# A change to a kernel

A Trainium2 kernel in Tile. Each change is traced through the code before it is run; then its result is given, and at the end why.

## The inputs

From the reference program:

~~~python
D_MODEL = 1024
BATCH = 1
SEQ = 1024
DEPTH = 1
MEM_LEN = 256
MIX_WIDTH = D_MODEL // 2
N_BRANCH = 4
GDN_HEADS = 4
GDN_HEAD_DIM = MIX_WIDTH // GDN_HEADS
GDN_CHUNK = 64
GDN_CONV = 4
S5_GROUP = 16
S5_GROUPS = MIX_WIDTH // S5_GROUP
S5_STATE = 64
LRU_BLOCKS = 8
LRU_BLOCK = MIX_WIDTH // LRU_BLOCKS
LRU_CONV = 4
LRU_C = 8.0
SC_CONV = 3
XA_HEADS = 4
XA_HEAD_DIM = D_MODEL // XA_HEADS
D_FF = 128 * ((8 * D_MODEL // 3 + 127) // 128)
FFN_CONV = 3
EPS = 1e-6
IN_SIZES = (3 * MIX_WIDTH, MIX_WIDTH, 2 * GDN_HEADS, 2 * GDN_HEADS, MIX_WIDTH, MIX_WIDTH, MIX_WIDTH,
            MIX_WIDTH, MIX_WIDTH, MIX_WIDTH, N_BRANCH * D_MODEL)
IN_WIDTH = sum(IN_SIZES)
kernel_name = "hybrid_parallel_gated_bidir_encoder"
~~~

The reference program's inputs, by name, type and shape:

~~~text
x: float32 [1, 1024, 1024]
mem: float32 [1, 256, 1024]
mix_norm: float32 [1, 1024]
w_in: float32 [1, 1024, 9232]
gdn_conv: float32 [1, 4, 1536]
gdn_a_log: float32 [1, 2, 4]
gdn_dt_bias: float32 [1, 2, 4]
gdn_out_norm: float32 [1, 128]
s5_lambda_re: float32 [1, 2, 32, 64]
s5_lambda_im: float32 [1, 2, 32, 64]
s5_log_step: float32 [1, 2, 32]
s5_b_re: float32 [1, 2, 32, 64, 16]
s5_b_im: float32 [1, 2, 32, 64, 16]
s5_c_re: float32 [1, 2, 32, 16, 64]
s5_c_im: float32 [1, 2, 32, 16, 64]
s5_d: float32 [1, 512]
s5_glu_w: float32 [1, 512, 512]
s5_glu_b: float32 [1, 512]
lru_conv_w: float32 [1, 4, 512]
lru_conv_b: float32 [1, 512]
lru_gate_a_w: float32 [1, 2, 8, 64, 64]
lru_gate_a_b: float32 [1, 2, 512]
lru_gate_x_w: float32 [1, 2, 8, 64, 64]
lru_gate_x_b: float32 [1, 2, 512]
lru_lambda: float32 [1, 2, 512]
sc_conv: float32 [1, 3, 512]
w_branch: float32 [1, 4, 512, 1024]
w_mix_out: float32 [1, 1024, 1024]
xa_norm: float32 [1, 1024]
xa_mem_norm: float32 [1, 1024]
xa_w_q: float32 [1, 1024, 1024]
xa_w_kv: float32 [1, 1024, 2048]
xa_w_o: float32 [1, 1024, 1024]
ffn_norm: float32 [1, 1024]
ffn_w_up: float32 [1, 1024, 5632]
ffn_conv_w: float32 [1, 3, 5632]
ffn_conv_b: float32 [1, 5632]
ffn_w_down: float32 [1, 2816, 1024]
final_norm: float32 [1024]
~~~

## The kernel

This version passes the check below. Parts that the changes do not touch are left out, as marked.

~~~python
import math
from contextlib import ExitStack
from functools import partial
import numpy as np
import concourse.bass as bass
import concourse.tile as tile
from concourse import mybir
from concourse._compat import with_exitstack
F32 = mybir.dt.float32
F32R = mybir.dt.float32r
AF = mybir.ActivationFunctionType
ALU = mybir.AluOpType
AX = mybir.AxisListType
PSUM = bass.MemoryType.PSUM
DRAM = bass.MemoryType.DRAM
P = 128
S = 1024
D = 1024
KD = 8
NFF = 22
EPS = 1e-6
ADD, SUB, MUL, MAX, MIN = ALU.add, ALU.subtract, ALU.mult, ALU.max, ALU.min
_VEC = [("mixn", 8), ("xan", 8), ("xamn", 8), ("ffnn", 8), ("finn", 8), ("gon", 1), ("gconv", 48), ("lconv", 16),
        ("lconvb", 4), ("sconv", 12), ("fconv", 132), ("fconvb", 44), ("glub", 4), ("lab", 8), ("lxb", 8),
        ("llam", 8), ("alog", 8), ("dtb", 8), ("s5d", 32), ("lre", 32), ("lim", 32), ("lst", 32)]
_OFF, NV = {}, 0
# ... lines 27 to 29 left out
_CST = [("ident", 128), ("trif", 128), ("trib", 128), ("ntrif", 128), ("ntrib", 128), ("negf", 128), ("negb", 128),
        ("off", 256), ("ma", 64), ("i32", 32), ("half", 2)]
_COF, NC_ = {}, 0
# ... lines 33 to 35 left out
def _consts():
    r = np.arange(P)
    m, c = r[:, None], r[None, :]
    o = {"ident": m == c, "trif": m <= c, "trib": m >= c}
    o = {k: v.astype(np.float32) for k, v in o.items()}
    o["ntrif"], o["ntrib"] = -o["trif"], -o["trib"]
# ... lines 42 to 44 left out
    for d in range(2):
        a, b = (m, c) if d == 0 else (c, m)
        off.append((a // 64 == b // 64) & (a // 32 % 2 == 1) & (b // 32 % 2 == 0))
    o["off"] = np.concatenate(off, 1)
# ... lines 49 to 53 left out
def _blocks(w):
    k, n = w.shape
    return w.reshape(k // P, P, n // P, P).transpose(2, 1, 0, 3)
def _layout(i):
# ... lines 58 to 62 left out
    v = {
        "mixn": cols(f("mix_norm")[0]), "xan": cols(f("xa_norm")[0]), "xamn": cols(f("xa_mem_norm")[0]),
        "ffnn": cols(f("ffn_norm")[0]), "finn": cols(f("final_norm")), "gon": f("gdn_out_norm")[0][:, None],
        "gconv": taps(f("gdn_conv")[0]), "lconv": taps(f("lru_conv_w")[0]), "lconvb": cols(f("lru_conv_b")[0]),
        "sconv": taps(f("sc_conv")[0]), "fconv": taps(f("ffn_conv_w")[0]), "fconvb": cols(f("ffn_conv_b")[0]),
        "glub": cols(f("s5_glu_b")[0]), "lab": cols(f("lru_gate_a_b")[0]), "lxb": cols(f("lru_gate_x_b")[0]),
        "llam": cols(f("lru_lambda")[0]), "alog": rep(f("gdn_a_log")[0]), "dtb": rep(f("gdn_dt_bias")[0]),
        "s5d": np.tile(f("s5_d")[0].reshape(32, 16).T, (8, 1)), "lre": dp(f("s5_lambda_re")[0]),
# ... lines 71 to 83 left out
    sc = lambda n: f(n)[0].transpose(0, 3, 1, 2).reshape(P, 512)
    rows = lambda x: x.reshape(-1, 8, P).transpose(2, 1, 0)
    a = {
        "x": rows(f("x")[0]), "mem": rows(f("mem")[0]), "vec": np.concatenate([v[n] for n, _ in _VEC], 1),
        "cst": _consts(), "wi": _blocks(wm), "wba": w[:, 2048:2064].reshape(8, P, 16).transpose(1, 0, 2),
        "s5p": np.stack([sb("s5_b_re"), sb("s5_b_im"), sc("s5_c_re"), sc("s5_c_im")], 1),
# ... lines 90 to 96 left out
class _K:
    def __init__(self, ctx, tc, a):
        self.tc, self.nc, self.a = tc, tc.nc, a
        nc = self.nc
        pool = lambda **k: ctx.enter_context(tc.tile_pool(**k))
# ... lines 102 to 106 left out
        self.vec = self.const.tile([P, NV], F32, name="vec")
        nc.sync.dma_start(self.vec, a["vec"])
        self.cst = {}
        self.ident = self.const.tile([P, P], F32, name="ident")
        nc.sync.dma_start(self.ident, a["cst"][:, 0:P])
        self.ones = self.const.tile([P, P], F32, name="ones")
        nc.vector.memset(self.ones, 1.0)
        self.mhalf = self.const.tile([P, 8], F32, name="mhalf")
        nc.vector.memset(self.mhalf, -0.5)
        self.th = self.dram.tile([32, P, S], F32, name="thd")
        self.yd = self.dram.tile([4, 4, P, S], F32, name="yd")
        self.lo = "pool"
    def v(self, name, i=0, n=1):
        o = _OFF[name] + i
        return self.vec[:, o:o + n]
    def split(self, hi, lo, src, eng=None):
        self.nc.scalar.activation(hi, src, AF.Copy)
        e = self.nc.gpsimd if (eng or self.lo) == "pool" else self.nc.vector
        e.tensor_tensor(lo, src, hi.bitcast(F32), SUB)
    def weights(self, src, kt=8, pool=None, step=4):
        pool = pool or self.wp
        def part(k, n):
            raw = pool.tile([P, step, P], F32, name="wr")[:, :n]
            wh = pool.tile([P, step, P], F32R, name="wh")[:, :n]
            wl = pool.tile([P, step, P], F32R, name="wl")[:, :n]
            self.nc.sync.dma_start(raw, src[:, k:k + n])
            self.split(wh, wl, raw)
            return wh, wl
        return [(lambda k=k: part(k, min(step, kt - k))) for k in range(0, kt, step)]
    def mm3(self, ps, parts, rh, rl, n=S):
        step = min(n, 512)
        nb = len(parts)
        k = -1
        for b, part in enumerate(parts):
            wh, wl = part()
            m = wh.shape[1]
            for i in range(m):
                k += 1
                for j, (w, r) in enumerate(((wh, rh), (wh, rl), (wl, rh))):
                    first, last = k == 0 and j == 0, b == nb - 1 and i == m - 1 and j == 2
                    for o in range(0, n, step):
                        self.nc.tensor.matmul(ps[:, o:o + step], w[:, i], r[:, k, o:o + step], start=first, stop=last)
                    if not last:
                        yield True
    def proj(self, src, rh, rl, kt=8, n=S, **kw):
        ps = self.pp.tile([P, S], F32, name="pp")[:, :n]
        yield from self.mm3(ps, self.weights(src, kt, **kw), rh, rl, n=n)
        return ps
    def run(self, gen):
        while True:
            try:
                next(gen)
            except StopIteration as e:
                return e.value
    def stt(self, out, in0, s, in1, op0, op1):
        self.nc.vector.scalar_tensor_tensor(out, in0, s, in1, op0, op1)
    def tt(self, out, a, b, op, eng=None):
        (eng or self.nc.vector).tensor_tensor(out, a, b, op)
    def ts(self, out, a, s1, s2, op0, op1=None, eng=None):
        e = eng or self.nc.vector
        if op1 is None:
            e.tensor_scalar(out, a, s1, None, op0)
        else:
            e.tensor_scalar(out, a, s1, s2, op0, op1)
    def conv(self, out, src, taps, left, bias=0.0):
        n = out.shape[-1]
        self.nc.scalar.activation(out, src, AF.Identity, bias=bias, scale=taps[:, left:left + 1])
        for j in range(taps.shape[-1]):
            s = j - left
            if s < 0:
                self.stt(out[:, -s:], src[:, :n + s], taps[:, j:j + 1], out[:, -s:], MUL, ADD)
            elif s > 0:
                self.stt(out[:, :n - s], src[:, s:], taps[:, j:j + 1], out[:, :n - s], MUL, ADD)
    def rows(self, pool, col, nt):
        dg = pool.tile([P, 8, P], F32, name="dg", bufs=1)[:, :nt]
        self.tt(dg, self.ident.unsqueeze(1).to_broadcast([P, nt, P]), col.unsqueeze(2).to_broadcast([P, nt, P]), MUL)
        f = dg.rearrange("p a b -> p (a b)")
        out = []
        for o in range(0, nt * P, 512):
            e = min(512, nt * P - o)
            ps = self.sm.tile([P, 512], F32, name="sm")[:, :e]
            self.nc.tensor.matmul(ps, self.ones, f[:, o:o + e], start=True, stop=True)
            out.append(ps)
        return out
    def colsum(self, acc, nt):
        ss = self.sm.tile([P, 512], F32, name="sm")[:, :nt]
        for t in range(nt):
            self.nc.tensor.matmul(ss[:, t:t + 1], acc[:, t * P:(t + 1) * P], self.ones[:, 0:1], start=True, stop=True)
        return ss
    def rstd(self, pool, ss, scale, eps):
        n = ss.shape[-1]
        r = pool.tile([P, 8], F32, name="rstd")[:, :n]
        self.ts(r, ss, scale, eps, MUL, ADD)
        self.nc.gpsimd.tensor_tensor(r, r, self.mhalf[:, :n], ALU.pow)
        return r
    def sumsq(self, pool, x, n, accs):
        if not accs:
            acc = pool.tile([P, S], F32, name="sqa", bufs=1)[:, :n]
            self.nc.scalar.activation(acc, x, AF.Square)
            accs.append(acc)
        else:
            sq = pool.tile([P, S], F32, name="hn")[:, :n]
            self.nc.scalar.activation(sq, x, AF.Square)
            self.tt(accs[0], accs[0], sq, ADD)
    def normed(self, pool, xs, acc, gain, hh, hl):
        r = self.rstd(pool, self.colsum(acc, 8), 1.0 / D, EPS)
        yield
        ps = self.rows(pool, r, 8)
        for k in range(KD):
            t = pool.tile([P, S], F32, name="hn")
            for i, p in enumerate(ps):
                c = slice(512 * i, 512 * i + 512)
                self.stt(t[:, c], xs(k)[:, c], self.v(gain, k), p, MUL, MUL)
            self.split(hh[:, k], hl[:, k], t, "dve")
        yield
    def residual(self, pool, x, ps, j, gain, hh, hl, accs):
        self.tt(x, x, ps, ADD)
        self.gained(pool, x, j, gain, hh, hl, accs)
    def gained(self, pool, x, j, gain, hh, hl, accs):
        self.nc.scalar.activation(hh[:, j], x, AF.Copy, scale=self.v(gain, j))
        self.stt(hl[:, j], x, self.v(gain, j), hh[:, j].bitcast(F32), MUL, SUB)
        self.sumsq(pool, x, x.shape[-1], accs)
    def rrow(self, pool, keep, acc, n=S):
        r = self.rstd(pool, self.colsum(acc, n // P), 1.0 / D, EPS)
        yield
        out = keep.tile([P, n], F32, name="rrow")
        for i, p in enumerate(self.rows(pool, r, n // P)):
            self.nc.scalar.activation(out[:, 512 * i:512 * i + p.shape[-1]], p, AF.Copy)
        yield out
class Fill:
    def __init__(self):
        self.queue, self.mid = [], False
    def add(self, *gens):
        self.queue += gens
    def step(self):
        while self.queue:
            try:
                self.mid = next(self.queue[0])
                return True
            except StopIteration:
                self.queue.pop(0)
                self.mid = False
        return False
    def __call__(self, n):
        for _ in range(n):
            if not self.step():
                break
    def flush(self):
        while self.mid:
            self.step()
    def drain(self):
        while self.step():
            pass
class SPhase:
    def __init__(self, K, ctx, hh, hl, fill):
        self.K, self.nc, self.tc, self.fill = K, K.nc, K.tc, fill
        self.hh, self.hl = hh, hl
        self.pool = ctx.enter_context(K.tc.tile_pool(name="sp", bufs=1))
        self.ring = ctx.enter_context(K.tc.tile_pool(name="spr", bufs=1))
    def parts(self, *boxes):
        at = []
        def part(w):
            if not at or at[-1] + w > S:
                at.append(0)
                self.box = self.big(boxes[len(at) - 1])
            at[-1] += w
            return self.box[:, at[-1] - w:at[-1]]
        return part
    def big(self, n):
        return self.ring.tile([P, S], F32, name=n)
    def project(self, blk):
        return self.K.proj(self.K.a["wi"][blk], self.hh, self.hl)
    def short_conv(self, j):
        K, nc = self.K, self.nc
        pc = yield from self.project(SC + j)
        c = self.big("w0")
        nc.scalar.activation(c, pc, AF.Copy)
        yield False
        px = yield from self.project(SX + j)
        cx = self.big("w1")
        K.tt(cx, px, c, MUL)
        cv = self.big("w2")
        K.conv(cv, cx, K.v("sconv", 3 * j, 3), 1)
        yield False
        pb = yield from self.project(SB + j)
        y = self.big("w3")
        K.tt(y, pb, cv, MUL)
        nc.sync.dma_start(K.yd[3, j], y)
        yield False
    def lru_prep(self):
        K, nc = self.K, self.nc
        t = lambda n, w=8: self.pool.tile([P, w], F32, name=n)
        self.sp = softplus(K, self.parts("hf"), K.v("llam", 0, 8), -1.0)
        self.c4, self.c2n, self.hba, self.hbx = t("c4"), t("c2n"), t("hba"), t("hbx")
        K.ts(self.c4, self.sp, 2.0, None, MUL)
        K.ts(self.c2n, self.sp, -4.0, None, MUL)
        K.ts(self.hba, K.v("lab", 0, 8), 0.5, None, MUL)
        K.ts(self.hbx, K.v("lxb", 0, 8), 0.5, None, MUL)
    def lru(self, j):
        K, nc = self.K, self.nc
        lw = self.ring.tile([P, 2, 2, P], F32, name="lw")
        nc.sync.dma_start(lw, K.a["lw"][j])
        xc = self.big("xc")
        K.conv(xc, (yield from self.project(LX + j)), K.v("lconv", 4 * j, 4), 2, K.v("lconvb", j))
        yield False
        pg = yield from self.project(LG + j)
        gl = self.big("gl")
        nc.scalar.activation(gl, pg, AF.Gelu_apprx_tanh)
        yield False
        hs = []
        for d in range(2):
            i = 4 * d + j
            tg = []
            for k, b in ((0, self.hba), (1, self.hbx)):
                ps = K.pp.tile([P, S], F32, name="pp")
# ... lines 322 to 325 left out
                t = self.big(f"w{k}")
                nc.scalar.activation(t, ps, AF.Tanh, bias=b[:, i:i + 1], scale=0.5)
                tg.append(t)
                yield False
            thr, thi = tg
            a, t2 = self.big("w2"), self.big("w3")
            nc.scalar.activation(t2, thr, AF.Tanh, bias=self.c4[:, i:i + 1], scale=self.c4[:, i:i + 1])
            nc.scalar.activation(a, thr, AF.Exp, bias=self.c2n[:, i:i + 1], scale=self.c2n[:, i:i + 1])
            K.stt(a, a, 1.0, t2, ADD, MUL)
            K.ts(a, a, -1.0, 1.0, MUL, ADD)
            nc.scalar.activation(t2, t2, AF.Sqrt)
            K.stt(t2, a, 1.0, t2, ADD, MUL)
            K.stt(thi, thi, 1.0, xc, ADD, MUL)
            K.tt(thi, thi, t2, MUL)
            h = self.big("hf") if d == 0 else self.big("w0")
            r = (lambda x: x) if d == 0 else (lambda x: x[:, ::-1])
            nc.vector.tensor_tensor_scan(r(h), r(a), r(thi), 0.0, MUL, ADD)
            hs.append(h)
        K.tt(hs[0], hs[0], hs[1], ADD)
        K.stt(hs[0], hs[0], 0.5, gl, MUL, MUL)
        nc.sync.dma_start(K.yd[2, j], hs[0])
    def s5_prep(self):
        K, nc, tc = self.K, self.nc, self.tc
        G = 32
        N = [0]
        def t(w=G):
            N[0] += 1
            return tmp.tile([P, w], F32, name=f"s5t{N[0]}")
        s5 = self.s5 = self.pool.tile([P, 4, 512], F32, name="s5p")
        nc.sync.dma_start(s5, K.a["s5p"])
        H = self.H = self.pool.tile([P, P, 64], F32, name="H")
        self.apb = [self.pool.tile([P, G, 8], F32, name=f"apb{i}") for i in range(2)]
        self.apc = [self.pool.tile([P, G, 8], F32, name=f"apc{i}") for i in range(2)]
        self.a8r, self.a8i = [self.pool.tile([P, 64], F32, name=f"a8{i}") for i in range(2)]
        ub = self.ub = K.dram.tile([32, 8, 16, P], F32, name="ubuf")
        self.tb = K.dram.tile([8, P, 4, P], F32, name="tbuf")
        self.zb = K.dram.tile([32, 16, 8, P], F32, name="zbuf")
        with tc.tile_pool(name="s5tmp", bufs=1) as tmp:
            st, lr, th, mag = t(), t(), t(), t()
            box = [t(), t(), t()]
            def part(w):
                box.append(box.pop(0))
                return box[-1]
            li = K.v("lim", 0, G)
            exact_exp(K, part, st, K.v("lst", 0, G))
            K.ts(lr, K.v("lre", 0, G), -1e-4, None, MIN)
            K.tt(mag, lr, st, MUL)
            exact_exp(K, part, mag, mag)
            K.tt(th, li, st, MUL)
            k = t()
# ... lines 376 to 380 left out
            for c in (c1, c2, c3):
                K.stt(th, k, -c, th, MUL, ADD)
            K.ts(th, th, 3.1415925, -3.1415925, MIN, MAX)
            sn, cs = t(), t()
            K.stt(cs, th, -1.0, th, MUL, MAX)
            K.ts(cs, cs, -1.0, math.pi / 2, MUL, ADD)
            nc.scalar.activation(sn, th, AF.Sin)
            nc.scalar.activation(cs, cs, AF.Sin)
            pw = [tmp.tile([P, 9, G], F32, name=f"pw{i}") for i in range(2)]
# ... lines 390 to 394 left out
            q = [tmp.tile([P, 4, G], F32, name=f"pq{i}") for i in range(2)]
            for n in (1, 2, 4):
                br = re[:, n:n + 1].to_broadcast([P, n, G])
                bi = im[:, n:n + 1].to_broadcast([P, n, G])
                xr, xi = re[:, 1:n + 1], im[:, 1:n + 1]
                q0, q1 = q[0][:, :n], q[1][:, :n]
                K.tt(q0, xr, br, MUL)
                K.tt(q1, xi, bi, MUL)
                K.tt(re[:, n + 1:2 * n + 1], q0, q1, SUB)
                K.tt(q0, xr, bi, MUL)
                K.tt(q1, xi, br, MUL)
                K.tt(im[:, n + 1:2 * n + 1], q0, q1, ADD)
# ... lines 407 to 412 left out
            for o in (0, G):
                nc.vector.tensor_copy(self.a8r[:, o:o + G], re[:, 8])
                K.ts(self.a8i[:, o:o + G], im[:, 8], -1.0 if o == 0 else 1.0, None, MUL)
            den, q0, q1, am, fr, fi = t(), t(), t(), t(), t(), t()
            K.tt(den, lr, lr, MUL)
# ... lines 418 to 428 left out
            K.tt(fi, q0, den, MUL)
            b3 = lambda x: x.unsqueeze(2).to_broadcast([P, G, 16])
            v3 = lambda x: x.rearrange("p (g j) -> p g j", j=16)
            w = [x.rearrange("p g t j -> p (g t) j") for x in self.tmps()]
# ... lines 433 to 437 left out
    def s5_u(self, j):
        K, nc = self.K, self.nc
        ps = self.K.run(self.project(S5U + j))
        u = self.big("w0" if j % 2 else "w1")
        nc.scalar.activation(u.rearrange("p (t c) -> p t c", c=P), ps.rearrange("p (c t) -> p t c", t=8), AF.Copy)
        for g in range(8):
            nc.sync.dma_start(self.ub[8 * j + g].rearrange("t j c -> j t c"),
                              u[16 * g:16 * g + 16].rearrange("p (t c) -> p t c", c=P))
    def cmul(self, ap, x, y, o, tmps):
        K = self.K
        v = lambda q: q[:, 64 * o:64 * o + 64].rearrange("p (g j) -> p g j", j=16).unsqueeze(2).to_broadcast([P, 4, 8, 16])
        a = [z[:, 4 * o:4 * o + 4].unsqueeze(3).to_broadcast([P, 4, 8, 16]) for z in ap]
        x, y = v(x), v(y)
        for i, (t, p, q) in enumerate(zip(tmps, (a[0], a[1], a[0], a[1]), (x, y, y, x))):
            K.tt(t, p, q, MUL, self.nc.gpsimd if i % 2 else None)
    def tmps(self):
        return [self.ring.tile([P, 4, 8, 16], F32, name=f"cm{i}") for i in range(4)]
    def load_u(self, o):
        u = self.ring.tile([P, 4, P], F32, name="u", bufs=2)
        self.nc.sync.dma_start(u, self.ub[4 * o:4 * o + 4].rearrange("g t j c -> (t j) g c"))
        return u
    def s5_in(self):
        K, nc, fill = self.K, self.nc, self.fill
        s5 = self.s5
        wb = [self.pool.tile([P, 4, 15, 16], F32, name=f"wb{i}") for i in range(2)]
        for w in wb:
            nc.gpsimd.memset(w[0:64, :, 8:15], 0.0)
            nc.gpsimd.memset(w[64:P, :, 0:7], 0.0)
        late = []
        for o in range(8):
            t = self.tmps()
            self.cmul(self.apb, s5[:, 0], s5[:, 1], o, t)
            for i, op in ((0, SUB), (1, ADD)):
                K.tt(t[2 * i], t[2 * i], t[2 * i + 1], op)
                nc.scalar.activation(wb[i][0:64, :, 0:8], t[2 * i][0:64], AF.Copy)
                nc.vector.tensor_copy(wb[i][64:P, :, 7:15], t[2 * i][64:P])
            u = self.load_u(o)
            wt = []
            for i in range(2):
                ps = K.sm.tile([P, 4, P], F32, name="sm")
                for g in range(4):
                    nc.tensor.transpose(ps[:, g], t[2 * i][:, g], K.ident)
                wt.append(self.ring.tile([P, 4, P], F32, name=f"wt{i}"))
                nc.scalar.activation(wt[i], ps, AF.Copy)
            L = self.ring.tile([P, 4, 256], F32, name="L")[0:16, :, 0:240]
            for q in range(2):
                pl = K.sm.tile([P, 512], F32, name="sm")[0:16, 0:480].rearrange("p (g n) -> p g n", g=2)
# ... lines 485 to 490 left out
            tT = self.ring.tile([P, 4, P], F32, name="tT", bufs=2)
            for k in range(8):
                nc.sync.dma_start(tT[16 * k:16 * k + 16], L[:, :, (7 - k) * 16:(7 - k) * 16 + P])
            for i in range(2):
                pv = K.sm.tile([P, 4, P], F32, name="sm")
# ... lines 496 to 509 left out
    def s5_turn(self, o, tT):
        K, nc = self.K, self.nc
        ps = K.sm.tile([P, 4, P], F32, name="sm")
        for g in range(4):
            nc.tensor.transpose(ps[:, g], tT[:, g], K.ident)
        tt = self.ring.tile([P, 4, P], F32, name="tt")
        nc.scalar.activation(tt, ps, AF.Copy)
        nc.sync.dma_start(self.tb[o], tt)
    def s5_negc(self):
        self.nci = self.pool.tile([P, 512], F32, name="nci")
        self.K.ts(self.nci, self.s5[:, 3], -1.0, None, MUL)
    def s5_scan(self):
        nc, H = self.nc, self.H
        eng = nc.gpsimd
        t1 = [self.pool.tile([P, 64], F32, name=f"sc{i}") for i in range(2)]
        for c in range(1, P):
            h = H[:, c - 1]
            sw = h.rearrange("p (r g) -> p r g", r=2)[:, ::-1]
            eng.tensor_tensor(t1[0], self.a8r, h, MUL)
            eng.tensor_tensor(t1[1].rearrange("p (r g) -> p r g", r=2),
                              self.a8i.rearrange("p (r g) -> p r g", r=2), sw, MUL)
            eng.tensor_tensor(t1[0], t1[0], t1[1], ADD)
            eng.tensor_tensor(H[:, c], H[:, c], t1[0], ADD)
    def s5_out(self, o):
        K, nc, H, s5 = self.K, self.nc, self.H, self.s5
        t = self.tmps()
        self.cmul(self.apc, s5[:, 2], s5[:, 3], o, t)
        ct = [self.ring.tile([P, 4, P], F32, name=f"wt{i}") for i in range(2)]
# ... lines 538 to 541 left out
        tt = self.ring.tile([P, 4, P], F32, name="tT", bufs=2)
        nc.sync.dma_start(tt, self.tb[o])
        E = self.ring.tile([P, 2, 4, P], F32, name="L")
# ... lines 545 to 550 left out
        ps = K.sm.tile([P, 4, P], F32, name="sm")
# ... lines 552 to 555 left out
        y = self.ring.tile([P, 4, P], F32, name="tt")
# ... lines 557 to 561 left out
    def s5_glu(self):
        K, nc = self.K, self.nc
        zc = lambda k: self.zb[8 * k:8 * k + 8].rearrange("g j t c -> (g j) (t c)")
        z = self.pool.tile([P, 2, 4, S], F32R, name="H")
# ... lines 566 to 569 left out
        hb = self.pool.tile([P, 4], F32, name="hglb")
# ... lines 571 to 580 left out
LN2L = math.log(2.0) - LN2H
def exact_exp(K, part, out, x):
    k, r, q = [part(x.shape[-1]) for _ in range(3)]
    K.ts(k, x, 1.0 / math.log(2.0), 12582912.0, MUL, ADD)
# ... lines 585 to 593 left out
    K.tt(out, q, k, MUL)
def softplus(K, part, x, sign):
    nc = K.nc
    z, w, w2, r, o = [part(x.shape[-1]) for _ in range(5)]
# ... lines 598 to 612 left out
class Scalars:
    def __init__(self, K, ctx):
        self.K = K
        self.c = ctx.enter_context(K.tc.tile_pool(name="gs", bufs=1))
        self.t = lambda n, dt=F32: self.c.tile([P, 2, 4, 8], dt, name=f"g_{n}")
    def run(self, hh, hl, part):
        K, nc, t = self.K, self.K.nc, self.t
# ... lines 620 to 623 left out
        wh = self.c.tile([P, 8, 16], F32R, name="wbah")
        wl = self.c.tile([P, 8, 16], F32R, name="wbal")
        K.split(wh, wl, w, "dve")
        ps = K.pp.tile([P, S], F32, name="pp")[0:16]
        yield from K.mm3(ps, [lambda: (wh, wl)], hh, hl)
        row = part(S)[0:16]
        nc.scalar.activation(row, ps, AF.Copy)
        yield False
        pt = K.sm.tile([P, 512], F32, name="sm")[:, 0:P].rearrange("p (t c) -> p t c", c=16)
# ... lines 633 to 651 left out
        pg = K.sm.tile([P, 512], F32, name="sm")[:, 0:P].rearrange("p (a d n) -> p a d n", a=2, d=2)
# ... lines 653 to 667 left out
class GPhase:
    def __init__(self, K, ctx, hh, hl, fill, sc):
        self.K, self.nc, self.tc, self.fill = K, K.nc, K.tc, fill
# ... lines 671 to 674 left out
        pool = lambda n, b: ctx.enter_context(K.tc.tile_pool(name=n, bufs=b))
        self.c, self.p, self.r = pool("gc", 1), pool("gp", 1), pool("gr", 2)
        o0 = _COF["off"]
        cst = self.cst = self.c.tile([P, NC_ - o0], F32, name="gcst")
# ... lines 679 to 683 left out
        cr = self.c.tile([P, 7 * P], F32R, name="gcr")
        for i in range(7):
            w = self.p.tile([P, 8, P], F32, name=f"w{i % 2}")[:, 0]
# ... lines 687 to 693 left out
    def w(self, i):
        return self.p.tile([P, 8, P], F32, name=f"w{i}").rearrange("p a b -> p (a b)")
    def t3(self, n, pool=None, u=8):
        return (pool or self.p).tile([P, u, P], F32, name=n)
    def proj(self, blk):
        return self.K.proj(self.K.a["wi"][blk], self.hh, self.hl)
    def silu2(self, blk, ps, out=None):
        K, nc = self.K, self.nc
        c, th = self.w(0), self.w(1)
        K.conv(c, ps, K.v("gconv", 4 * blk, 4), 2)
        nc.scalar.activation(th, c, AF.Tanh, scale=0.5)
        o = c if out is None else out.rearrange("p a b -> p (a b)")
        K.stt(o, th, 1.0, c, ADD, MUL)
        return o
    def squares(self, x):
        s = self.w(1)
        self.nc.scalar.activation(s, x, AF.Square)
        return s
    def power(self, name, ss, scale, eps):
        K = self.K
        r = self.r.tile([P, 8], F32, name=name)
        if isinstance(eps, float):
            K.ts(r, ss, scale, eps, MUL, ADD)
        else:
            K.stt(r, ss, scale, eps, MUL, ADD)
        self.nc.gpsimd.tensor_tensor(r, r, K.mhalf, ALU.pow)
        return r
    def transposed(self, x, out, scale=None):
        K, nc = self.K, self.nc
        x = x if len(x.shape) == 3 else x.rearrange("p (a b) -> p a b", a=8)
        for q in range(2):
            ps = K.sm.tile([P, 4, P], F32, name="sm")
            c = slice(4 * q, 4 * q + 4)
            for i in range(4):
                nc.tensor.transpose(ps[:, i], x[:, 4 * q + i], K.ident)
            if scale is None:
                nc.scalar.activation(out[:, c], ps, AF.Copy)
            else:
                K.tt(out[:, c], ps, scale[:, c].unsqueeze(2).to_broadcast([P, 4, P]), MUL)
    def gram(self, a, b, name):
        K, nc = self.K, self.nc
        o = self.t3(name)
        for q in range(2):
            ps = K.sm.tile([P, 4, P], F32, name="sm")
            for i in range(4):
                nc.tensor.matmul(ps[:, i], a[:, 4 * q + i], b[:, 4 * q + i], start=True, stop=True)
            nc.scalar.activation(o[:, 4 * q:4 * q + 4], ps, AF.Copy)
        return o
    def heads(self):
        K, nc, fill = self.K, self.nc, self.fill
# ... lines 744 to 746 left out
        for h in range(4):
# ... lines 748 to 762 left out
            G = self.gram(kT, kT, "G")
            QK = self.gram(kT, qT, "QK")
            E, PT = self.E, self.t3("PT", u=16)
# ... lines 766 to 776 left out
            qs = self.qs = self.r.tile([P, 8], F32, name="qs")
# ... lines 778 to 801 left out
    def decays(self, h):
        K, nc = self.K, self.nc
        E = self.E = self.t3("E", u=16)
        for d in range(2):
            for q in range(2):
                ps = K.sm.tile([P, 4, P], F32, name="sm")
# ... lines 808 to 817 left out
    def sm16(self, n, w):
        return self.p.tile([P, 16, w], F32, name=n)
    def natural(self):
        K, nc, E = self.K, self.nc, self.E
        Bn = self.Bn = self.t3("Bn", u=16)
        for q in range(4):
            ps = K.sm.tile([P, 4, P], F32, name="sm")
            for i in range(4):
                nc.tensor.transpose(ps[:, i], E[:, 4 * q + i], K.ident)
            nc.scalar.activation(Bn[:, 4 * q:4 * q + 4], ps, AF.Copy)
    def base(self):
        K, nc, E = self.K, self.nc, self.E
# ... lines 830 to 848 left out
    def merge(self):
        K, nc, fill = self.K, self.nc, self.fill
# ... lines 851 to 856 left out
        p1 = K.sm.tile([P, 16, 32], F32, name="sm")
# ... lines 858 to 869 left out
        p2 = K.sm.tile([P, 16, 32], F32, name="sm")
# ... lines 871 to 881 left out
        ps = [K.sm.tile([P, 8, 64], F32, name="sm") for d in range(2)]
        for d, (a, o) in enumerate(((hi, lo), (lo, hi))):
            for i in range(8):
                u = 8 * d + i
                nc.tensor.matmul(ps[d][o, i], Bn[a, u, o], prev[a, u], start=True, stop=True)
                if i % 4 == 3:
                    fill(1)
            nc.scalar.activation(t1[o, 8 * d:8 * d + 8], ps[d][o], AF.Copy)
        nc.vector.transpose(fl(zt), fl(prev))
        u0, u1, c0, c1 = slice(0, 8), slice(8, 16), slice(0, 32), slice(32, 64)
        for u, q, r, c, e in ((u0, c1, c0, c0, c1), (u1, slice(64, 96), slice(96, P), c1, c0)):
            nc.vector.tensor_copy(zt[q, u, c], zt[r, u, e])
            nc.gpsimd.memset(zt[r, u, e], 0.0)
        nc.vector.tensor_copy(Y[lo, :, lo], prev[lo])
        nc.scalar.copy(Y[hi, :, hi], prev[hi])
        fill(3)
        ps = [K.sm.tile([P, 8, 64], F32, name="sm") for d in range(2)]
        for d, (a, o) in enumerate(((hi, lo), (lo, hi))):
            for i in range(8):
                u = 8 * d + i
                nc.tensor.matmul(ps[d][o, i], zt[o, u], t1[o, u], start=True, stop=True)
                if i % 4 == 3:
                    fill(1)
            nc.scalar.activation(Y[o, 8 * d:8 * d + 8, a], ps[d][o], AF.Copy, scale=-1.0)
        fill(3)
    def chain(self, h):
        K, nc, fill = self.K, self.nc, self.fill
        o = self.o = self.t3("QK")
        St = [None, None]
        sm = lambda n, p=self.p: p.tile([P, P], F32, name=n)
# ... lines 912 to 914 left out
        for step in range(8):
            cs = (step, 7 - step)
            col = lambda x, d: x[:, d, h, cs[d]:cs[d] + 1]
            bank = lambda: K.sm.tile([P, 4, P], F32, name="sm")
            pa = bank()
            R, vn, vd, S1 = [[None] * 2 for _ in range(4)]
            if step:
                for d, c in enumerate(cs):
                    mm(pa[:, d], self.kT[:, c], St[d])
                pb = bank()
                for d, c in enumerate(cs):
                    mm(pb[:, d], self.qT[:, c], St[d])
            elif step < 7:
                pb = bank()
            if step:
                fill(1)
            for d, c in enumerate(cs):
                if step == 0:
                    R[d] = self.vtok[:, c]
                else:
                    R[d] = sm(f"R{d}")
                    K.stt(R[d], pa[:, d], col(self.egn, d), self.vtok[:, c], MUL, ADD)
            add()
            for d, c in enumerate(cs):
                mm(pa[:, 2 + d], self.Y[:, 8 * d + c], R[d])
            for d, c in enumerate(cs):
                vd[d], vn[d] = sm(f"vd{d}"), sm(f"vn{d}")
                K.ts(vd[d], pa[:, 2 + d], col(self.kd, d), None, MUL)
            for d, c in enumerate(cs):
                nc.scalar.activation(vn[d], pa[:, 2 + d], AF.Copy, scale=col(self.beta, d))
            fill(2)
            if step < 7:
                for d, c in enumerate(cs):
                    mm(pb[:, 2 + d], self.ktok[:, c], vd[d])
                for d, c in enumerate(cs):
                    S1[d] = sm(f"S{d}", self.r)
                    if step == 0:
                        nc.vector.tensor_copy(S1[d], pb[:, 2 + d])
                    else:
                        K.stt(S1[d], St[d], col(self.glast, d), pb[:, 2 + d], MUL, ADD)
            pc = bank()
            for d, c in enumerate(cs):
                mm(pc[:, d], self.PT[:, 8 * d + c], vn[d])
            add = partial(self.outcome, h, step, cs, pb, pc, seen)
            St = S1
            fill(1)
        add()
    def outcome(self, h, step, cs, pb, pc, seen):
        K, nc, o = self.K, self.nc, self.o
        for d, c in enumerate(cs):
            eg = self.eg[:, d, h, c:c + 1]
            if step == 0:
                nc.scalar.activation(o[:, c], pc[:, d], AF.Copy)
            elif c in seen:
                K.stt(o[:, c], pb[:, d], eg, o[:, c], MUL, ADD)
            else:
                nc.scalar.activation(o[:, c], pb[:, d], AF.Copy, scale=eg)
            seen.add(c)
        if step:
            for d, c in enumerate(cs):
                K.tt(o[:, c], o[:, c], pc[:, d], ADD)
    def finish(self, h):
        K, nc, o = self.K, self.nc, self.o
        fl = lambda x: x.rearrange("p a b -> p (a b)")
        sq = self.t3("w0")
        nc.scalar.activation(fl(sq), fl(o), AF.Square)
        ss = self.r.tile([P, 8], F32, name="oss")
        nc.vector.tensor_reduce(ss, sq, AX.X, ADD)
        r = self.power("or", ss, 1.0 / P, self.qs)
        K.tt(o, o, r.unsqueeze(2).to_broadcast([P, 8, P]), MUL)
    def finish_out(self, h):
        K, nc, o, zs = self.K, self.nc, self.o, self.zs
        for q in range(2):
            ps = K.sm.tile([P, 512], F32, name="sm")
            for i in range(4):
                nc.tensor.transpose(ps[:, i * P:i * P + P], o[:, 4 * q + i], K.ident)
            c = slice(512 * q, 512 * q + 512)
            K.stt(zs[:, c], ps, K.v("gon"), zs[:, c], MUL, MUL)
        nc.sync.dma_start(K.yd[0, h], zs)
def gate_tile(K, pool, i, hh, hl):
    ps = yield from K.proj(K.a["wi"][GT + i], hh, hl)
    t = pool.tile([P, S], F32, name="tho")
    K.nc.scalar.activation(t, ps, AF.Tanh, scale=0.5)
    K.nc.sync.dma_start(K.th[i], t)
    yield False
def branches(K, big):
    nc, tc = K.nc, K.tc
    mg = big.tile([P, 2, KD, S], F32R, name="big")
    with tc.tile_pool(name="br", bufs=1) as p, tc.tile_pool(name="brr", bufs=2) as r:
        acc = p.tile([P, KD, S], F32, name="acc")
        for n, m in enumerate((1, 2, 3, 0)):
            y = r.tile([P, 2, 4, S], F32R, name="yhl")
            sc = 0.25 if m < 2 else 0.5
            for k in range(4):
                raw = r.tile([P, S], F32, name="yraw")
                nc.sync.dma_start(raw, K.yd[m, k])
                nc.scalar.activation(y[:, 0, k], raw, AF.Copy, scale=sc)
                K.stt(y[:, 1, k], raw, sc, y[:, 0, k].bitcast(F32), MUL, SUB)
            for j in range(KD):
                th = r.tile([P, S], F32, name="thi")
# ... lines 1015 to 1017 left out
                if n == 0:
                    K.stt(a, th, 1.0, ps, ADD, MUL)
                else:
                    K.stt(th, th, 1.0, ps, ADD, MUL)
                    K.tt(a, a, th, ADD)
                if n == 3:
                    K.split(mg[:, 0, j], mg[:, 1, j], a, "dve")
    return mg
def mem_kv(K, norm):
    nc, tc, a = K.nc, K.tc, K.a
    M = 256
    K.kvd = K.dram.tile([16, P, M], F32, name="kvd")
    with tc.tile_pool(name="kv", bufs=1) as p, tc.tile_pool(name="kvr", bufs=2) as r, \
            tc.tile_pool(name="kvw", bufs=5) as w:
        x = p.tile([P, KD, M], F32, name="mx")
        nc.sync.dma_start(x, a["mem"])
        hm = p.tile([P, 2, KD, M], F32R, name="hm")
        acc, row, late = [], None, []
        for k in range(KD):
            K.gained(r, x[:, k], k, "xamn", hm[:, 0], hm[:, 1], acc)
        rr = K.rrow(r, p, acc[0], M)
        for i in range(16):
            g = K.proj(a["wkv"][i], hm[:, 0], hm[:, 1], n=M, pool=w)
            if i < 2:
                for _ in range(18):
                    next(g)
                row = next(rr)
            if i in (1, 5, 8):
                next(norm)
            late.append((i, K.run(g)))
            while late and row is not None:
                j, ps = late.pop(0)
                t = r.tile([P, M], F32, name="kvt")
                K.tt(t, ps, row, MUL)
                nc.sync.dma_start(K.kvd[j], t)
def memory(K, p):
    nc = K.nc
    M = 256
    kT = p.tile([P, 2, KD, M], F32R, name="kT")
    vt = p.tile([P, 2, 2, D], F32R, name="vt")
    for i in range(KD):
        t = p.tile([P, M], F32, name="kvl", bufs=2)
        nc.sync.dma_start(t, K.kvd[i])
        K.split(kT[:, 0, i], kT[:, 1, i], t, "dve")
    for i in range(KD):
        t = p.tile([P, M], F32, name="kvl", bufs=2)
        nc.sync.dma_start(t, K.kvd[8 + i])
        ps = K.sm.tile([P, 512], F32, name="sm")[:, :M].rearrange("p (b c) -> p b c", b=2)
        for b in range(2):
            nc.tensor.transpose(ps[:, b], t[:, b * P:b * P + P], K.ident)
        c = slice(i * P, i * P + P)
        nc.scalar.activation(vt[:, 0, :, c], ps, AF.Copy)
        K.tt(vt[:, 1, :, c], ps, vt[:, 0, :, c].bitcast(F32), SUB)
    return kT, vt
def queries(K, xr, hx, qt, acc, ahead):
    rr = K.rrow(xr, xr, acc)
    row = None
    for i in range(KD):
        if i == KD - 1:
# ... lines 1077 to 1083 left out
        if i == 0:
            row = next(rr)
        t = xr.tile([P, S], F32, name="hn")
        K.tt(t, ps, row, MUL)
        K.split(qt[:, 0, i], qt[:, 1, i], t, "dve")
UNITS = [(h, t) for h in range(4) for t in range(8)]
def scores(K, p, qt, kT, n):
    nc = K.nc
    M = 256
    h, t = UNITS[n]
    c = slice(t * P, t * P + P)
    ps = K.sm.tile([P, 512], F32, name="sm")[:, :M]
    for k in range(2):
# ... lines 1097 to 1099 left out
    st = p.tile([P, 4], F32, name="st", bufs=4)
    nc.vector.reduce_max(st[:, 0:1], ps, axis=AX.X)
    K.ts(st[:, 1:2], st[:, 0:1], -0.0625, None, MUL)
    e = p.tile([P, M], F32, name="pe", bufs=4)
    nc.scalar.activation(e, ps, AF.Exp, bias=st[:, 1:2], scale=0.0625, accum_out=st[:, 2:3])
    nc.vector.reciprocal(st[:, 3:4], st[:, 2:3])
    K.ts(e, e, st[:, 3:4], None, MUL)
    return e
AHEAD = 3
def attend(K, p, pe, qt, ot, kT, vt, es):
    nc = K.nc
    M = 256
    def weigh(e, pt, t):
        pq = K.sm.tile([P, 512], F32, name="sm")[:, :M].rearrange("p (b c) -> p b c", b=2)
        for b in range(2):
            nc.tensor.transpose(pq[:, b], e[:, b * P:b * P + P], K.ident)
        c = slice(t % 4 * P, t % 4 * P + P)
        nc.scalar.activation(pt[:, 0, :, c], pq, AF.Copy)
        K.tt(pt[:, 1, :, c], pq, pt[:, 0, :, c].bitcast(F32), SUB)
    def values(h, q, pt):
        for k in range(2):
            d = 2 * h + k
            ps = K.pp.tile([P, S], F32, name="pp")[:, :512]
            v = vt[:, :, :, d * P:d * P + P]
            K.run(K.mm3(ps, [lambda: (v[:, 0], v[:, 1])], pt[:, 0], pt[:, 1], 512))
            c = slice(512 * q, 512 * q + 512)
            nc.scalar.activation(ot[:, 0, d, c], ps, AF.Copy)
            K.tt(ot[:, 1, d, c], ps, ot[:, 0, d, c].bitcast(F32), SUB)
            yield
    pv = []
    for n in range(AHEAD, len(UNITS) + AHEAD):
# ... lines 1131 to 1137 left out
        if t % 4 == 0:
            pt = p.tile([P, 2, 2, 512], F32R, name="pt", bufs=2)
# ... lines 1140 to 1145 left out
def ffn(K, X, hf, acc, xr, out):
    nc, tc, a = K.nc, K.tc, K.a
    groups = [(4 * i, min(4, NFF - 4 * i)) for i in range((NFF + 3) // 4)]
    with tc.tile_pool(name="ff", bufs=2) as r:
        rr = K.rrow(xr, xr, acc)
        row = []
        def up(f0, n):
            gs = []
            for i in range(n):
                f = f0 + i
                c = [r.tile([P, S], F32, name=f"c{b}", bufs=1) for b in range(2)]
                for b in range(2):
                    fb = f + NFF * b
                    g = K.proj(a["wup"][fb], hf[:, 0], hf[:, 1])
                    if not row:
                        for _ in range(14):
                            next(g)
                        next(rr)
                    ps = K.run(g)
                    if not row:
                        row.append(next(rr))
                    t = r.tile([P, S], F32, name="ut")
                    K.tt(t, ps, row[0], MUL)
                    K.conv(c[b], t, K.v("fconv", 3 * fb, 3), 1, K.v("fconvb", fb))
                nc.scalar.activation(c[0], c[0], AF.Silu)
                K.tt(c[0], c[0], c[1], MUL)
                g = r.tile([P, 2, S], F32R, name="g", bufs=7)
                K.split(g[:, 0], g[:, 1], c[0], "dve")
                gs.append(g)
            return gs
        def down(f0, n, gs):
            for j in range(KD):
                wh, wl = K.weights(a["wdn"][j][:, f0:f0 + n], n)[0]()
                ps = K.pp.tile([P, S], F32, name="pp")
                for i, g in enumerate(gs):
                    for q, (w, x) in enumerate(((wh, 0), (wh, 1), (wl, 0))):
                        for o in (0, 512):
                            nc.tensor.matmul(ps[:, o:o + 512], w[:, i], g[:, x, o:o + 512], start=i == 0 and q == 0,
                                             stop=i == n - 1 and q == 2)
                K.tt(X[:, j], X[:, j], ps, ADD)
        def part(f0, n, gs, step, c):
            acc = sq = None
            for j in range(KD):
                wh, wl = K.weights(a["wdn"][j][:, f0:f0 + n], n)[0]()
                ps = K.pp.tile([P, S], F32, name="pp")[:, :512]
                for i, g in enumerate(gs):
                    for k, (w, x) in enumerate(((wh, 0), (wh, 1), (wl, 0))):
                        nc.tensor.matmul(ps, w[:, i], g[:, x, c], start=i == 0 and k == 0, stop=i == n - 1 and k == 2)
                K.tt(X[:, j, c], X[:, j, c], ps, ADD)
                if j > 1:
                    K.tt(acc, acc, sq, ADD)
                sq = xr.tile([P, S], F32, name="hn")[:, :512] if j else xr.tile([P, S], F32, name="sqa")[:, :512]
                nc.scalar.activation(sq, X[:, j, c], AF.Square)
                acc = acc if j else sq
                if j in step:
                    yield
            K.tt(acc, acc, sq, ADD)
            yield
            r = K.rstd(xr, K.colsum(acc, 4), 1.0 / D, EPS)
            yield
            row = K.rows(xr, r, 4)[0]
            yield
            for j in range(KD):
                K.stt(X[:, j, c], X[:, j, c], K.v("finn", j), row, MUL, MUL)
                nc.sync.dma_start(out[:, j, c], X[:, j, c])
            yield
        last = None
        for f0, n in groups:
            g = up(f0, n)
            if last:
                down(*last)
            last = (f0, n, g)
        f0, n, gs = last
        one, two = [part(f0, n, gs, (2, 5) if q else (), slice(512 * q, 512 * q + 512)) for q in range(2)]
        with tc.manual_schedule(engines={mybir.EngineType.DVE}):
            for g in (one, two, one, two, one, two, one, two, two, two):
                next(g)
@with_exitstack
def tile_trunk(ctx, tc, a, out):
    ctx.enter_context(tc.manual_schedule(engines={mybir.EngineType.PE}))
    K = _K(ctx, tc, a)
    nc = tc.nc
    big = ctx.enter_context(tc.tile_pool(name="big", bufs=1))
    h = big.tile([P, 2, KD, S], F32R, name="big")
    hh, hl = h[:, 0], h[:, 1]
    with tc.tile_pool(name="xin", bufs=2) as xp:
        X = xp.tile([P, KD, S], F32, name="X", bufs=1)
        def norm():
            acc = []
            for k in range(KD):
                nc.sync.dma_start(X[:, k], a["x"][:, k])
                K.sumsq(xp, X[:, k], S, acc)
            yield
            yield from K.normed(xp, lambda k: X[:, k], acc[0], "mixn", hh, hl)
        mem_kv(K, norm())
    K.lo = "dve"
    fill = Fill()
    with tc.tile_pool(name="tho", bufs=1) as tp, ExitStack() as gs:
        gates = [gate_tile(K, tp, i, hh, hl) for i in range(32)]
        sc = Scalars(K, gs)
        with ExitStack() as c:
            s = SPhase(K, c, hh, hl, fill)
            fill.add(*gates[:3])
            for j in range(4):
                fill.add(s.short_conv(j), s.lru(j))
            fill.add(*gates[3:6])
            s.s5_prep()
            s.s5_negc()
            s.lru_prep()
            for j in range(4):
                s.s5_u(j)
            s.s5_in()
            waits = [12, 12, 46, 0]
            for go in sc.run(hh, hl, s.parts("xc", "gl", "hf")):
                if not go:
                    fill(waits.pop(0))
            fill(310)
# ... lines 1263 to 1268 left out
        K.lo = "pool"
# ... lines 1270 to 1275 left out
    x1d = K.dram.tile([KD, P, S], F32, name="x1d")
    right = ExitStack()
    with tc.tile_pool(name="bq", bufs=1) as bq:
        with tc.tile_pool(name="at", bufs=1) as at:
            with tc.tile_pool(name="xr", bufs=1) as xr:
                hx = bq.tile([P, 2, KD, S], F32R, name="bigq")
                acc = []
                with tc.tile_pool(name="x1", bufs=1) as xp:
                    for j in range(KD):
                        x = xp.tile([P, S], F32, name="X")
                        nc.sync.dma_start(x, a["x"][:, j])
                        ps = K.run(K.proj(a["wmo"][j], mg[:, 0], mg[:, 1]))
                        K.residual(xr, x, ps, j, "xan", hx[:, 0], hx[:, 1], acc)
                        nc.sync.dma_start(x1d[j], x)
                kT, vt = memory(K, at)
                qt = big.tile([P, 2, KD, S], F32R, name="big")
                es = {}
                queries(K, xr, hx, qt, acc[0], lambda: es.update({n: scores(K, at, qt, kT, n) for n in range(AHEAD)}))
            with tc.tile_pool(name="att", bufs=1) as p:
                ot = bq.tile([P, 2, KD, S], F32R, name="bigq")
                attend(K, p, at, qt, ot, kT, vt, es)
        xr = right.enter_context(tc.tile_pool(name="xr2", bufs=1, side="right"))
        X = xr.tile([P, KD, S], F32, name="X")
        hf = big.tile([P, 2, KD, S], F32R, name="big")
        acc = []
        for j in range(KD):
            nc.sync.dma_start(X[:, j], x1d[j])
            ps = K.run(K.proj(a["wo"][j], ot[:, 0], ot[:, 1]))
            K.residual(xr, X[:, j], ps, j, "ffnn", hf[:, 0], hf[:, 1], acc)
    ffn(K, X, hf, acc[0], xr, out)
    right.close()
def kernel(**inputs):
    import concourse.bacc as bacc
    from concourse.bass_utils import run_bass_kernel_spmd
    arrays = _layout(inputs)
    nc = bacc.Bacc("TRN2", target_bir_lowering=False, num_devices=1)
    aps = {n: nc.dram_tensor(f"in_{n}", x.shape, mybir.dt.from_np(x.dtype), kind="ExternalInput").ap()
           for n, x in arrays.items()}
    out = nc.dram_tensor("out", (P, KD, S), F32, kind="ExternalOutput").ap()
# ... lines 1315 to 1320 left out
~~~

## The check

Each version is built for the chip and then run in the instruction-level simulator with its race detector on. The run must end, and the outputs must be finite and agree with the reference within bounds. A version can fail by a data race, a semaphore race, a deadlock, NaN or inf, wrong values, a read of memory that it has not written, or a refusal by the build. The simulator fills memory that was never written with NaN and refuses most reads of bytes that still belong to an earlier tile. Tile gives a tile its slot at its first write; tiles of one tag take their slots in the order in which the code first writes them, while other ready work may be reordered; a deadlock over slots is found when the kernel is built.

## Change 1, to the kernel above

~~~diff
--- before.py
+++ after.py
@@ -177,9 +177,10 @@
                 self.stt(out[:, -s:], src[:, :n + s], taps[:, j:j + 1], out[:, -s:], MUL, ADD)
             elif s > 0:
                 self.stt(out[:, :n - s], src[:, s:], taps[:, j:j + 1], out[:, :n - s], MUL, ADD)
-    def rows(self, pool, col, nt):
+    def rows(self, pool, col, nt, gp=False):
         dg = pool.tile([P, 8, P], F32, name="dg", bufs=1)[:, :nt]
-        self.tt(dg, self.ident.unsqueeze(1).to_broadcast([P, nt, P]), col.unsqueeze(2).to_broadcast([P, nt, P]), MUL)
+        self.tt(dg, self.ident.unsqueeze(1).to_broadcast([P, nt, P]), col.unsqueeze(2).to_broadcast([P, nt, P]), MUL,
+                self.nc.gpsimd if gp else None)
         f = dg.rearrange("p a b -> p (a b)")
         out = []
         for o in range(0, nt * P, 512):
@@ -1183,7 +1184,7 @@
                             nc.tensor.matmul(ps[:, o:o + 512], w[:, i], g[:, x, o:o + 512], start=i == 0 and q == 0,
                                              stop=i == n - 1 and q == 2)
                 K.tt(X[:, j], X[:, j], ps, ADD)
-        def part(f0, n, gs, step, c):
+        def part(f0, n, gs, step, c, early):
             acc = sq = None
             for j in range(KD):
                 wh, wl = K.weights(a["wdn"][j][:, f0:f0 + n], n)[0]()
@@ -1203,10 +1204,17 @@
             yield
             r = K.rstd(xr, K.colsum(acc, 4), 1.0 / D, EPS)
             yield
-            row = K.rows(xr, r, 4)[0]
-            yield
+            row = K.rows(xr, r, 4, early)[0]
+            if early:
+                rs = xr.tile([P, S], F32, name="rrow")[:, :512]
+                nc.scalar.activation(rs, row, AF.Copy)
+                row = rs
             for j in range(KD):
-                K.stt(X[:, j, c], X[:, j, c], K.v("finn", j), row, MUL, MUL)
+                if early:
+                    nc.scalar.activation(X[:, j, c], X[:, j, c], AF.Copy, scale=K.v("finn", j))
+                    nc.gpsimd.tensor_tensor(X[:, j, c], X[:, j, c], row, MUL)
+                else:
+                    K.stt(X[:, j, c], X[:, j, c], K.v("finn", j), row, MUL, MUL)
                 nc.sync.dma_start(out[:, j, c], X[:, j, c])
             yield
         last = None
@@ -1216,9 +1224,9 @@
                 down(*last)
             last = (f0, n, g)
         f0, n, gs = last
-        one, two = [part(f0, n, gs, (2, 5) if q else (), slice(512 * q, 512 * q + 512)) for q in range(2)]
+        one, two = [part(f0, n, gs, (1, 5) if q else (), slice(512 * q, 512 * q + 512), not q) for q in range(2)]
         with tc.manual_schedule(engines={mybir.EngineType.DVE}):
-            for g in (one, two, one, two, one, two, one, two, two, two):
+            for g in (one, two, one, two, one, two, two, two):
                 next(g)
 @with_exitstack
 def tile_trunk(ctx, tc, a, out):
~~~

### Trace

1. Hunk by hunk.
- `rows` gains `gp=False`. With it set, the `dg` product goes to `nc.gpsimd` instead of the vector engine. Tag "dg" and the PSUM tag "sm" are the same as before.
- `part` gains `early`.
- The tail of `part`: one `yield` after `rows` is removed. When `early`, a tile of tag "rrow" in `xr` is filled from the PSUM row by ScalarE, then each `X[:, j, c]` is scaled in place by ScalarE and multiplied in place by GpSimd. Otherwise the old `stt` stays.
- Steps become `(1, 5)` for the second half, `early` is `not q`, and the `next` list shrinks from ten entries to eight.

2. Do the generator counts match? For `one` (q=0, step `()`) the yields are: after the last `K.tt(acc, acc, sq, ADD)`, after `rstd`, and at the end. That is 3. For `two` they are after j=1, after j=5, after the accumulate, after `rstd`, and at the end, which is 5. The list `(one, two, one, two, one, two, two, two)` holds one ×3 and two ×5. No `StopIteration` arises, and both reach their final `yield`, which follows `nc.sync.dma_start(out[:, j, c], ...)` for j=7. All 16 output pieces are issued.

3. Resulting code order: one-1 (j=0..7 and the sum), two-1 (j=0,1), one-2 (`rstd`), two-2 (j=2..5), one-3 (row, scale, store), two-3 (j=6,7 and the sum), two-4 (`rstd`), two-5 (row, scale, store). PE order is fixed for the whole trunk, and DVE order is fixed inside this block. ACT and Pool are not fixed by a printed line.

4. Can slots deadlock on "sqa"? The pool `xr2` has `bufs=1`. In two-1, j=0, `sq` is a new "sqa" tile, while `one`'s `acc` is the old one and is still to be read by `K.colsum(acc, 4)` in one-2. So the Square of `two` at j=0 must wait for that colsum on PE.
PE order before the colsum holds the matmuls of `two` j=0 and j=1. They need weights, `gs` and pp slots, and pp slots are freed by `K.tt(X[:, j, c], ..., ps, ADD)` on DVE.
DVE order in two-1 is only those two adds, since `if j > 1` is false for j=0 and 1. So DVE does not wait for the Square there, PE reaches the colsum, "sqa" is freed, and the Square runs. The first accumulating add of `two` is at j=2, in two-2, which comes after one-2's `self.ts(r, ...)` in DVE order. With the old step value 2, DVE already met that add before the `ts`; the new order waits less. This place closes.

5. Tag "hn", also one buffer. `two` j=1 writes it after `one`'s j=7 tile is read by the final add of one-1, which precedes it in DVE order. At j=2 the add reads the j=1 tile before the new `sq` is written. At j=7 the same alternation holds, and the closing add reads the last tile. No cycle.

6. Tag "rrow": who holds it? `rr = K.rrow(xr, xr, acc)` made `out = keep.tile([P, n], F32, name="rrow")` in the same `xr`, with n = S. The new tile is `[P, S]` F32 under the same tag, so it shares that slot and adds no bytes. Is the old row still needed? Its readers are `K.tt(t, ps, row[0], MUL)` in `up`. The final `up` call runs in the group loop, before either `part` generator is advanced, and `down` does not read it. The release therefore depends only on earlier work, and ACT's first write of `rs` can take the slot.

7. Is `rs` fully written before use? `rs` is the 512-column slice. `K.rows(xr, r, 4, early)` has nt=4, so one trip with o=0, e=512 gives a single `[P, 512]` tile. The ACT Copy writes all 512 columns, and the GpSimd multiply reads those same 512. Every byte read has a writer.

8. Operand legality. GpSimd must not touch PSUM, as the Trainium skill's PSUM page states. Its new operands are `self.ident`, `col` (= `r`, from `pool.tile`), `dg`, `X` and `rs`: all SBUF, all F32. The name `row` is rebound to `rs` before the loop, so the PSUM tile never reaches GpSimd. Broadcast inputs on GpSimd are like those already in `cmul`. The ACT Copy with `scale=K.v("finn", j)` is a `[P, 1]` pointer, the form `gained` uses; the ScalarE page allows a per-partition scale.

9. GpSimd neighbours. `r` is written by `nc.gpsimd.tensor_tensor(r, r, self.mhalf[:, :n], ALU.pow)` and then read by GpSimd for `dg`. The GPSIMD page warns that consecutive Pool instructions are no barrier between cores when partitions cross. Here each output partition reads its own partition only, and Tile also tracks the dependency. The later in-place multiplies on distinct j touch distinct slices, with ACT writing each slice first and the DMA following the multiply. Those are RAW and WAR dependencies in one tile that Tile orders across engines.

10. Is `X` shared dangerously between halves? `one` touches columns 0..511 and `two` columns 512..1023. In one-3 the ACT scale of `X[:, j, c]` follows the DVE add and the Square of one-1, which read the unscaled values. No later reader of the first half's columns exists except the GpSimd multiply and the store. A coarser tracker would only add waits to earlier accesses.

11. PE in one-3: the `ones` matmul waits for `dg` on Pool, which waits for `r`. `r` needs one-2's DVE `ts`, ahead of two-2 in DVE order, and the colsum, ahead in PE order. `K.split` with `K.lo = "pool"` (set in `tile_trunk`) also puts weight remainders on Pool. Could a weight part for `two` j=6 sit before `dg` on Pool and wait on it? Its wp slots are freed by matmuls of earlier parts, j≤5, which precede the row matmul in PE order. If it sits behind `dg`, it merely runs later. Neither arrangement closes a cycle. The wp depth is left out of `__init__`, but this argument does not need it.

12. "dg", "rstd" and "sm": `two`'s `r` in two-4 waits until Pool has read `one`'s, already emitted in one-3. `two`'s `dg` waits for `one`'s row matmul, earlier on PE. The "sm" row tile is now read once by ACT and freed, so it is held for less time than under eight `stt` reads.

13. Values: (x·g)·row against the former (x·g)·row, the same product in fp32, up to rounding at most. `dg` is ident times r, unchanged in value.

14. Weighing: no fault found. The riskiest new access is the reuse of the single "rrow" slot, closed by `K.tt(t, ps, row[0], MUL)` being confined to `up`, all before the parts. Next is the "sqa" wait, closed by `if j > 1`. The forecast is a pass, with residual doubt about scheduling of ACT and Pool.

Verdict before the run: it passes the check (chance of passing: 90 in 100).

### Result

The version passed the check.

## Why change 1 passed

A near version was refused by the build:

~~~text
ValueError: I-19243: Engine Pool is invalid for TensorScalarPtr instruction. Must be DVE. A scalar_tensor_tensor runs only on the Vector engine (DVE), and the compiler refuses the program. Use nc.vector.scalar_tensor_tensor
  line 1321, in kernel: tile_trunk(tc, aps, out)
  line 1310, in tile_trunk: ffn(K, X, hf, acc[0], xr, out)
  line 1227, in ffn: next(g)
  line 1213, in part: (nc.gpsimd if early else nc.vector).scalar_tensor_tensor(X[:, j, c], X[:, j, c], K.v("finn", j), row,
~~~

From that version to this one:

~~~diff
--- before.py
+++ after.py
@@ -1211,6 +1211,9 @@
                 row = rs
             for j in range(KD):
-                (nc.gpsimd if early else nc.vector).scalar_tensor_tensor(X[:, j, c], X[:, j, c], K.v("finn", j), row,
-                                                                         MUL, MUL)
+                if early:
+                    nc.scalar.activation(X[:, j, c], X[:, j, c], AF.Copy, scale=K.v("finn", j))
+                    nc.gpsimd.tensor_tensor(X[:, j, c], X[:, j, c], row, MUL)
+                else:
+                    K.stt(X[:, j, c], X[:, j, c], K.v("finn", j), row, MUL, MUL)
                 nc.sync.dma_start(out[:, j, c], X[:, j, c])
             yield
~~~

The easiest place to break was the scaling of the first half by gain and row once it leaves the Vector engine. `K.stt` there is one `scalar_tensor_tensor` with a per-partition scalar, `K.v("finn", j)`, and a tensor, `row`.

The near version sent that same fused instruction to `nc.gpsimd` when `early`. The build refused it: "Engine Pool is invalid for TensorScalarPtr instruction. Must be DVE", raised at that line in `part`. The rule, that a `scalar_tensor_tensor` runs only on the Vector engine, comes from the message.

The passing version splits the work. `nc.scalar.activation(X[:, j, c], X[:, j, c], AF.Copy, scale=K.v("finn", j))` does the per-partition gain on ScalarE, and `nc.gpsimd.tensor_tensor(X[:, j, c], X[:, j, c], row, MUL)` leaves GpSimd a plain two-tensor product, the kind `cmul` already gives it. `K.stt` stays on the vector engine for the second half.

The other operand rule, that GpSimd cannot reach PSUM, is from the Trainium skill's PSUM page. `row = rs` satisfies it: the ScalarE copy moves the row into SBUF before the multiply reads it.

Slots hold too. The old tile in the single "rrow" buffer is last read by `K.tt(t, ps, row[0], MUL)` in `up`, before any `part` starts.

The trace in hindsight. Step 8 decided it: operands in SBUF, a plain `tensor_tensor` on GpSimd, the scale on ScalarE. It did not state that the fused form is barred from Pool, which is the rule the message gives.

Recounted: three yields for `one`, five for `two`, eight `next` calls; one 512-column row tile from nt=4; 16 stores.

Step 11 said that its argument does not need the left-out wp depth. For the weight part of j=6 that holds, since the matmuls of j≤5 precede the row matmul in PE order at any depth; the step did not treat j=7, whose slot may wait on the matmuls of j=6, which come after it. The pass settles the doubt about ACT and Pool slot order for the build and the simulator; on a chip it is not run.

To carry over. When an instruction is moved to another engine, check that the engine accepts that instruction form, and that its operands lie in memory it can reach: here a `scalar_tensor_tensor` became a ScalarE scale plus a GpSimd `tensor_tensor` on an SBUF copy of the row.
